# A change to a kernel

A Trainium2 kernel in Tile. Each change is traced through the code before it is run; then its result is given, and at the end why.

## The inputs

From the reference program:

~~~python
D_MODEL = 2048
BATCH = 1
SEQ = 256
DEPTH = 1
HEAD_DIM = 64
N_MIXERS = 4
GROUP_WIDTH = D_MODEL // N_MIXERS
N_HEADS = GROUP_WIDTH // HEAD_DIM
NSA_KV_HEADS = 2
NSA_GQA = N_HEADS // NSA_KV_HEADS
CMP_LEN = 32
CMP_STRIDE = 16
SLC_LEN = 64
SLC_TOP = 16
WINDOW = 512
FORCE_BONUS = 1.0e3
N_BUCKETS = 32
MAX_DISTANCE = 1024
CONV_W = 3
CHUNK = 128
Q_BLOCK = 128
D_FF = -(-8 * D_MODEL // (3 * 256)) * 256
NEG_INF = -1.0e30
A_Q_COLS = N_HEADS * HEAD_DIM
A_KV_COLS = 6 * NSA_KV_HEADS * HEAD_DIM
A_GATE_COLS = 3 * N_HEADS
B_COLS = 3 * GROUP_WIDTH
C_COLS = 2 * GROUP_WIDTH
D_COLS = 3 * GROUP_WIDTH
SPLIT_POINTS = (A_Q_COLS, A_Q_COLS + A_KV_COLS, A_Q_COLS + A_KV_COLS + A_GATE_COLS, A_Q_COLS + A_KV_COLS + A_GATE_COLS + B_COLS, A_Q_COLS + A_KV_COLS + A_GATE_COLS + B_COLS + C_COLS)
W_IN_COLS = SPLIT_POINTS[-1] + D_COLS
CHUNK_2 = 64
D_PLE = 256
EPS = 1e-6
POOL_WIDTH = D_MODEL // 2
POOL_WINDOWS = (2, 4, 8, 16)
POOL_GROUPS = len(POOL_WINDOWS)
def setup_inputs(seed=0):
    out = dict(first_inputs(seed))
    for name, value in second_inputs(seed + 1).items():
        if name != "x":
            out[name + "_2"] = value
    return out
def setup_inputs(seed=0):
    import zlib
    import numpy as np
    out = dict(_drawn_inputs(seed))
    spreads = {}
    factors = {'q_gain': 3.347,
     'k_gain': 3.217,
     'mix_norm_gain_2': 3.833,
     'q_lat_gain_2': 8.0,
     'kv_lat_gain_2': 7.998,
     'q_norm_gain_2': 8.0,
     'k_norm_gain_2': 8.0,
     'ffn_norm_gain_2': 17.016,
     'ple_norm_gain_2': 64.0}
    for name, (base, spread) in spreads.items():
        noise = np.random.default_rng([zlib.crc32(name.encode()), seed]).standard_normal(out[name].shape)
        drawn = base * np.exp(spread * noise) if base else spread * noise
        out[name] = __import__('jax').numpy.asarray(drawn.astype(out[name].dtype))
    for name, factor in factors.items():
        out[name] = (out[name] * factor).astype(out[name].dtype)
    return out
~~~

## The kernel

This version passes the check below. Parts that the changes do not touch are left out, as marked.

~~~python
import numpy as np
import concourse.bass as bass
import concourse.tile as tile
from concourse import mybir
F32 = mybir.dt.float32
F32R = mybir.dt.float32r
BF = mybir.dt.bfloat16
I32 = mybir.dt.int32
U32 = mybir.dt.uint32
AF = mybir.ActivationFunctionType
OP = mybir.AluOpType
AX = mybir.AxisListType
T = 256
D = 2048
DFF = 5632
NEG = -1.0e30
CH = 1024
GORD = [3, 2, 1, 0]
HORD = [0, 4, 1, 5, 2, 6, 3, 7]
def blocks(w):
    k, c = w.shape
    b = w.reshape(k // 128, 128, c // 128, 128).transpose(2, 0, 1, 3).reshape(-1, 8, 128, 128)
    return np.ascontiguousarray(b.transpose(0, 2, 1, 3)).reshape(-1, 128, CH)
def rows(w, n):
    k, c = w.shape
    return np.ascontiguousarray(w.reshape(k // (128 * n), n, 128, c).transpose(0, 2, 1, 3)).reshape(-1, 128, n * c)
def cols(v):
    return v.reshape(-1, 128).T
COLS = {}
CONST = {}
def rel_bucket_np(n):
    import math
    n = np.maximum(n, 0)
    nf = np.maximum(n, 1).astype(np.float32)
    large = 16 + (np.log(nf / np.float32(16)) / np.float32(math.log(64)) * np.float32(16)).astype(np.int32)
    return np.where(n < 16, n, np.minimum(large, 31))
def layout(i):
# ... lines 38 to 65 left out
    kr = w2[:, 2048:]
    a["w_lat"] = blocks(np.concatenate([w2[:, 1536:2048], w2[:, 1024:1536], kr, kr], axis=1))
    grp = lambda w: np.concatenate([w[..., g * 256:g * 256 + 256] for g in GORD], axis=-1)
    a["w_pc"] = blocks(grp(w2[:, :1024]))
    wp = i["w_pool_2"][0][GORD]
    a["w_pool"] = np.ascontiguousarray(wp.reshape(4, 2, 128, 2, 128).transpose(0, 3, 1, 2, 4).reshape(2, 8, 128, 128)
                                       .transpose(0, 2, 1, 3)).reshape(2, 128, CH)
    uq = i["w_uq_2"][0].reshape(512, 8, 192)
    a["w_uq"] = blocks(np.concatenate([uq[:, :, :128].reshape(512, 1024), uq[:, :, 128:].reshape(512, 512)], axis=1))
    ukv = i["w_ukv_2"][0].reshape(512, 8, 256)
    a["w_uk"] = blocks(np.ascontiguousarray(ukv[:, :, :128]).reshape(512, 1024))
    uv = np.ascontiguousarray(ukv[:, :, 128:]).reshape(512, 2, 512)
    a["w_uv"] = np.concatenate([rows(uv[:, j], 2) for j in range(2)], axis=0)
    wo2 = i["w_out_2"][0]
    a["w_o2a"] = blocks(grp(wo2[:1024].T).T)
# ... lines 81 to 116 left out
    for m in range(128):
        e = m % 64
        if e < 32:
            rot[m + 32, m] = -1.0
        else:
            rot[m - 32, m] = 1.0
    inv = (10000.0 ** (-np.arange(0, 64, 2) / 64.0)).astype(f)
    t = np.arange(T)
    inv16 = np.stack([1.0 / np.minimum(np.arange(16) + 1, wd) for wd in (2, 4, 8, 16)]).astype(f)
    keep = {
        "ident": np.eye(128, dtype=f),
        "iota": np.tile(r.astype(f), (128, 1)),
        "sel2": (r[:, None] // 64 == np.arange(2)[None, :]).astype(f),
        "one": np.ones((128, 1), f),
        "invf": np.tile(inv, 4)[:, None],
        "inv16": np.tile(inv16.reshape(1, 64), (128, 1)),
# ... lines 133 to 155 left out
    a["past"] = np.tile(np.where(dist < 0, f(NEG), f(0.0)).astype(f), (8, 1))
    a["cmaskb"] = np.concatenate([(r < 64).astype(f)[None, :], np.where(r >= 64, f(NEG), f(0.0)).astype(f)[None, :]], axis=1)
    return a
class Lanes:
    def __init__(self, n):
        self.lanes = [[] for _ in range(n)]
    def add(self, lane, gen):
        self.lanes[lane].append(gen)
    def step(self):
        for lane in self.lanes:
            while lane:
                try:
                    next(lane[0])
                    break
                except StopIteration:
                    lane.pop(0)
    def finish(self, which=None):
        while any(self.lanes if which is None else [self.lanes[j] for j in which]):
            self.step()
def program(tc, A, out, stage=99, dbg=None):
    nc = tc.nc
    import contextlib
    es = contextlib.ExitStack()
    pool = lambda name, bufs, **k: es.enter_context(tc.tile_pool(name=name, bufs=bufs, **k))
    const = pool("const", 1)
    big = pool("big", 10)
    rawp = pool("rawp", 4)
    hip = pool("hip", 3)
    lop = pool("lop", 3)
    accp = pool("accp", 4, space=bass.MemoryType.PSUM)
    bgA = pool("bgA", 2, space=bass.MemoryType.PSUM)
    bgO = pool("bgO", 1, space=bass.MemoryType.PSUM)
    bgN = pool("bgN", 1, space=bass.MemoryType.PSUM)
    dram = pool("scratch", 1, space=bass.MemoryType.DRAM)
    es.enter_context(tc.manual_schedule())
    V, S, G, PE, SP = nc.vector, nc.scalar, nc.gpsimd, nc.tensor, nc.sync
    def slab(name, dt=F32):
        return big.tile([128, 4096], dt, name=name, tag="big")
    class Carve:
        def __init__(self, name, dt=F32):
            self.t, self.n = slab(name, dt), 0
        def __call__(self, *shape, p=128):
            n = int(np.prod(shape))
            assert self.n + n <= 4096, (self.n, shape)
            v = self.t[:p, self.n:self.n + n]
            self.n += n
            if len(shape) > 1:
                names = "abcd"[:len(shape)]
                v = v.rearrange("p (%s) -> p %s" % (" ".join(names), " ".join(names)),
                                **{k: s for k, s in zip(names, shape)})
            return v
    def bank(p, name):
        return p.tile([128, 512], F32, name=name, tag="bank")
    order = []
    def add(name, first=0, last=None, F=CH):
        ap = A[name]
        for j in range(first, ap.shape[0] if last is None else last):
            order.append((ap[j], ap.shape[2]))
    def add_kout(name, nk, half):
        ap = A[name]
        for j in range(nk):
            order.append((ap[j * 128:(j + 1) * 128, half * CH:(half + 1) * CH], CH))
    add("w_aq"); add("w_av"); add("w_av1"); add("w_dqk"); add("w_dv"); add("w_cu"); add("w_cv"); add("w_b")
    add("w_out1"); add("w_out2")
    if stage > 1:
        add("w_gu")
        add_kout("w_down", 44, 0); add_kout("w_down", 44, 1)
    if stage > 2:
        add("w_lat"); add("w_uk"); add("w_uv"); add("w_pc", 0, 4); add("w_uq"); add("w_pc", 4); add("w_pool")
        add("w_o2a"); add("w_o2b")
    if stage > 3:
        add("w_pq"); add("w_u")
        add_kout("w_v", 128, 0); add_kout("w_v", 128, 1)
    if stage > 4:
        add("w_pp"); add("w_pg")
    st = dict(dma=0, split=0, cur=-1, blk=8)
    raw, hi, lo = {}, {}, {}
    def dma_one(part=1):
        j = int(st["dma"])
        if j < len(order):
            src, F = order[j]
            a, b = int(st["dma"] % 1 * F), int((st["dma"] % 1 + part) * F)
            if a == 0:
                raw[j] = rawp.tile([128, CH], F32, name="raw", tag="raw")
            SP.dma_start(raw[j][:, a:b], src[:, a:b])
            st["dma"] += part
    def split_one(part=1):
        j = int(st["split"])
        if j < len(order):
            F = order[j][1]
            a, b = int(st["split"] % 1 * F), int((st["split"] % 1 + part) * F)
            if a == 0:
                hi[j] = hip.tile([128, CH], F32R, name="whi", tag="whi")
                lo[j] = lop.tile([128, CH], F32R, name="wlo", tag="wlo")
            S.copy(hi[j][:, a:b], raw[j][:, a:b])
            V.tensor_sub(lo[j][:, a:b], raw[j][:, a:b], hi[j][:, a:b].bitcast(F32))
            st["split"] += part
            if b == F:
                del raw[j]
                dma_one()
    lanes = Lanes(5)
    flags = {}
    def until(name):
        while not flags.get(name):
            lanes.step()
    def next_chunk():
        if st["cur"] >= 0:
            del hi[st["cur"]], lo[st["cur"]]
            lanes.step()
        st["cur"] += 1
        while st["split"] <= st["cur"] + 2 and st["split"] < len(order):
            split_one()
        st["blk"] = 0
        return hi[st["cur"]], lo[st["cur"]]
    def next_block():
        if st["blk"] == 8:
            next_chunk()
        j = st["blk"]
        st["blk"] += 1
        c = st["cur"]
        return hi[c][:, j * 128:(j + 1) * 128], lo[c][:, j * 128:(j + 1) * 128]
    def mm3(ps, wh, wl, xh, xl, start, stop, **k):
        PE.matmul(ps, wh, xh, start=start, stop=False, **k)
        PE.matmul(ps, wh, xl, start=False, stop=False, **k)
        PE.matmul(ps, wl, xh, start=False, stop=stop, **k)
    def project(n, kb, x, done, k0=0, lag=0, ready=None):
        xh, xl = x
        pend = []
        for j in range(n):
            ps = bank(accp, "acc")
            for k in range(kb):
                wh, wl = next_block()
                mm3(ps[:, :T], wh, wl, xh[:, k0 + k], xl[:, k0 + k], k == 0, k == kb - 1)
            pend.append((j, ps))
            while pend and (ready is None or ready() or len(pend) > 3):
                if ready is not None and not ready():
                    while not ready():
                        lanes.step()
                jj, pp = pend.pop(0)
                done(jj, pp[:, :T])
        while pend:
            while ready is not None and not ready():
                lanes.step()
            jj, pp = pend.pop(0)
            done(jj, pp[:, :T])
    def project_t(widths, n_cols, x, done):
        xh, xl = x
        ps = [bank(accp, "acc") for _ in range(2)]
        nk = sum(widths)
        k = 0
        for w in widths:
            wh, wl = next_chunk()
            for j in range(w):
                h, l = wh[:, j * n_cols:(j + 1) * n_cols], wl[:, j * n_cols:(j + 1) * n_cols]
                for tt in range(2):
                    s = slice(tt * 128, tt * 128 + 128)
                    o = ps[tt][:, :n_cols]
                    PE.matmul(o, xh[:, k, s], h, start=k == 0, stop=False)
                    PE.matmul(o, xl[:, k, s], h, start=False, stop=False)
                    PE.matmul(o, xh[:, k, s], l, start=False, stop=k == nk - 1)
                k += 1
        st["blk"] = 8
        for tt in range(2):
            done(tt, ps[tt][:, :n_cols])
    def k_outer(nk, act, evac, first=None):
        parts = dict(first or {})
        seq = [(h, k) for h in range(2) for k in range(nk)]
        for n in range(2):
            if n not in parts:
                parts[n] = act(*seq[n])
        for n, (half, k) in enumerate(seq):
# ... lines 327 to 331 left out
            for j in range(8):
                wh, wl = next_block()
                o = ps[j // 2][:, (j % 2) * T:(j % 2) * T + T]
                PE.matmul(o, wh, ah, start=(k == 0 and j % 2 == 0), stop=False, skip_group_check=True)
                PE.matmul(o, wh, al, start=False, stop=False, skip_group_check=True)
                PE.matmul(o, wl, ah, start=False, stop=(k == nk - 1), skip_group_check=True)
# ... lines 338 to 340 left out
    keep = const.tile([128, nkeep], F32, name="keep")
    colt = const.tile([128, A["cols"].shape[1]], F32, name="colt")
    K = lambda n: keep[:, CONST[n][0]:CONST[n][0] + CONST[n][1]]
    C = lambda n, j=None: colt[:, COLS[n][0]:COLS[n][0] + COLS[n][1]] if j is None else \
        colt[:, COLS[n][0] + j:COLS[n][0] + j + 1]
    ident, iota, sel2, one = K("ident"), K("iota"), K("sel2"), K("one")
    rtok = const.tile([128, 2, 2], F32, name="rtok")
    rb = const.tile([128, T], F32, name="rb")
    sm = const.tile([128, 4, 64], F32, name="sm")
    acc_sq = const.tile([128, T], F32, name="acc_sq")
    sq = const.tile([128, 2, T], F32, name="sq")
    def rsqrt(v, y, z):
        G.tensor_scalar(y.bitcast(I32), v.bitcast(I32), -0.5, float(0x5f3759df), op0=OP.mult, op1=OP.add)
        for _ in range(3):
            G.tensor_mul(z, y, y)
            G.tensor_mul(z, z, v)
            G.tensor_scalar(z, z, -0.5, 1.5, op0=OP.mult, op1=OP.add)
            G.tensor_mul(y, y, z)
    def spread(dst, col):
        PE.transpose(dst, col.to_broadcast([128, 128]), ident)
    def x_norm(name, delay=0):
        flags[name] = False
        for _ in range(delay):
            yield
        p = bank(bgN, "pn")
        for tt in range(2):
            PE.matmul(p[:, tt:tt + 1], acc_sq[:, tt * 128:tt * 128 + 128], one, start=True, stop=True)
# ... lines 368 to 373 left out
        yield
        p = bank(bgN, "pn")
        for tt in range(2):
            spread(p[:, tt * 128:tt * 128 + 128], rtok[:, tt, 0:1])
        S.copy(rb, p[:, :T])
        flags[name] = True
        yield
    def part(h, l, src, gain):
        if gain is None:
            S.copy(h, src)
            (G if flags.get("gates") else V).tensor_sub(l, src, h.bitcast(F32))
        else:
            S.activation(h, src, AF.Identity, scale=gain)
            V.scalar_tensor_tensor(l, src, gain, h.bitcast(F32), op0=OP.mult, op1=OP.subtract)
    def x_block(j, x, gain, xh, xl, squares=True):
        part(xh[:, j], xl[:, j], x[:, j], gain[:, j:j + 1])
        if squares:
            x_square(j, x[:, j])
    def x_square(j, b, acc=acc_sq):
        s = sq[:, j % 2]
        if j == 0:
            S.activation(acc, b, AF.Square)
        else:
            S.activation(s, b, AF.Square)
            G.tensor_add(acc, acc, s)
    def residual(gain, xh, xl):
        def done(j, ps):
            V.tensor_add(x[:, j], x[:, j], ps)
            if j:
                x_block(j - 1, x, gain, xh, xl)
        return done
    def view3(t, n=16):
        return t[:, :n * T].rearrange("p (k t) -> p k t", t=T)
    def par(t):
        return view3(t[0]), view3(t[1])
    x = view3(slab("x"))
    xh, xl = view3(slab("xh", F32R)), view3(slab("xl", F32R))
    X = (xh, xl)
    x2 = view3(slab("x2"))
    G.memset(sm, 0.0)
    S.activation(sm[:, 3, 0:1], sm[:, 3, 0:1], AF.Square)
    p = bank(bgN, "pn")
    for _ in range(40):
        PE.matmul(p[:, :128], sm[:, 0, 0:1].bitcast(BF)[:, 0:1].to_broadcast([128, 128]), sm[:, 0:1].bitcast(BF)[:, 0, :128],
# ... lines 418 to 420 left out
    for n, (a, b) in enumerate(loads):
        SP.dma_start(x[:, a:b], A["xt"][:, a:b])
        dma_one(0.5 if n < 2 else 1)
    SP.dma_start(keep, A["keep"])
    for n, (a, b) in enumerate(loads):
        for j in range(a, b):
            x_block(j, x, C("norm_mix"), xh, xl, False)
        if n != 3:
            split_one(0.5 if n < 2 else 1)
    for j in range(0, 16, 4):
        G.tensor_mul(x2[:, j:j + 4], x[:, j:j + 4], x[:, j:j + 4])
    def x2_sum():
        for _ in range(3):
            yield
        for n in (8, 4, 2):
            V.tensor_add(x2[:, 0:n], x2[:, 0:n], x2[:, n:2 * n])
            if n == 8:
                yield
        V.tensor_add(acc_sq, x2[:, 0], x2[:, 1])
        yield
    lanes.add(0, x2_sum())
    lanes.add(0, x_norm("n1", 0))
    cA = Carve("cA")
    q, ksw, kcv, vsw = cA(4, T), cA(2, T), cA(2, T), cA(2, T)
    oa = q
    cM = Carve("cM")
    mixc = cM(A["mixc"].shape[1])
    M = lambda n: mixc[:, CONST[n][0]:CONST[n][0] + CONST[n][1]]
# ... lines 449 to 469 left out
    def bias_gen():
# ... lines 471 to 478 left out
        for _ in range(3):
# ... lines 480 to 483 left out
        scr = dram.tile([8, 512], F32, name="scr")
        G.dma_start(scr, bv)
        G.dma_start(gw, bass.AP(tensor=scr.tensor, offset=scr.offset, ap=[[1, 128], [512, 8], [1, 384]]))
        for _ in range(4):
# ... lines 488 to 493 left out
        for tt in range(2):
            p = bank(bgA, "pa")
            a0 = 159 - 128 * tt
            pv = p[:, :120].rearrange("p (h n) -> p h n", n=15)
# ... lines 498 to 502 left out
    def w1_gen():
        while not flags.get("n1"):
            yield
        G.dma_start(w1.rearrange("p i a e -> p (i a e)"), A["cmp1"])
        G.dma_start(w2.rearrange("p i d -> p (i d)"), A["cmp2"])
        G.tensor_copy(zb[:, :, :, 32:34], C("cpos").rearrange("p (i a h) -> p i a h", i=2, a=8))
        yield
    lanes.add(1, bias_gen())
    lanes.add(3, w1_gen())
    def pairs(fn, dst, tag, acc):
        banks = []
        def po(b):
            if not banks:
                banks.append(bank(bgO, "po"))
            return banks[0][:, b % 2 * T:b % 2 * T + T]
        def lane(j):
            for b in range(4):
                yield from fn(j, b, lambda b=b: po(b))
                n = flags[(tag, b)] = flags.get((tag, b), 0) + 1
                if n == 2:
                    S.copy(dst[:, b], po(b))
                    x_square(b, po(b), acc)
                    flags[(tag, "done", b)] = True
                while b and not flags.get((tag, "done", b - 1)):
                    yield
        return lane
    def group_norm(o, gain, h, l, c, wait=None, name=None, acc=None):
        while wait is not None and not flags.get(wait):
            yield
        if acc is None:
            acc = c[:, 0]
            for j in range(2):
# ... lines 535 to 538 left out
        yield
        p = bank(bgN, "pn")
        for tt in range(2):
            PE.matmul(p[:, tt:tt + 1], acc[:, tt * 128:tt * 128 + 128], one, start=True, stop=True)
# ... lines 543 to 546 left out
        yield
        p = bank(bgN, "pn")
        for tt in range(2):
            spread(p[:, tt * 128:tt * 128 + 128], sm[:, 1, 2 + tt:3 + tt])
# ... lines 551 to 558 left out
        flags[name] = True
        yield
    def a_done(j, ps):
        if j < 4:
            S.activation(sq6[:, j], ps, AF.Square)
            V.tensor_scalar(q[:, j], ps, C("q_gain"), 0.125, op0=OP.mult, op1=OP.mult)
        elif j < 6:
            S.activation(sq6[:, j], ps, AF.Square)
            V.tensor_scalar(ksw[:, j - 4], ps, C("k_gain"), None, op0=OP.mult)
        else:
            V.tensor_mul(kcv[:, j - 6], ps, rb)
    project(8, 16, X, a_done, ready=lambda: flags.get("n1"))
    def cmp_keys():
        for h in range(2):
            for g in range(2):
                G.dma_start(zz[64 * h:64 * h + 64, :, g, 0:T - h], kcv[64 * g:64 * g + 64, :, h:T])
        for _ in range(3):
# ... lines 576 to 579 left out
        yield
        p = bank(bgN, "pn")
        for i in range(2):
            for a in range(8):
                PE.matmul(p[:, 34 * i:34 * i + 34], w1[:, i, a], zb[:, i, a], start=a == 0, stop=a == 7)
        S.copy(zs, p[:, :68].rearrange("p (i n) -> p i n", i=2))
        yield
        p = bank(bgN, "pn")
        for i in range(2):
            o = p[:64, 32 * i:32 * i + 31]
# ... lines 590 to 600 left out
        yield
        p = bank(bgN, "pn")
        for g in range(2):
            PE.matmul(p[64 * g:64 * g + 64, :15], w2[:, 0], h1[:, 0, g, :15], start=True, stop=True)
# ... lines 605 to 609 left out
        yield
        p = bank(bgN, "pn")
        PE.matmul(p[:15, :2], ksq[:, :15], sel2, start=True, stop=True)
        v, y, t = sm[:15, 0, 36:38], sm[:15, 1, 36:38], sm[:15, 2, 36:38]
# ... lines 614 to 617 left out
        yield
        p = bank(bgN, "pn")
        PE.transpose(p[:, :15], widec[:15], ident[:15, :15])
        V.tensor_mul(kc[:, :15], kc[:, :15], p[:, :15])
# ... lines 622 to 624 left out
    def qk_norm():
        p = bank(bgN, "pn")
        for tt in range(2):
            for j in range(6):
# ... lines 629 to 640 left out
        for i in range(2):
# ... lines 642 to 644 left out
            yield
            p = bank(bgN, "pn")
            for tt in range(2):
                PE.transpose(p[:, tt * 128:tt * 128 + 128], wide[:, tt], ident)
# ... lines 649 to 652 left out
    def av_done(tt, ps):
        S.activation(vsw[:, tt], ps[:, :256], AF.Identity, scale=rtok[:, tt, 0:1])
        e = sm[:, 3, tt * 24:tt * 24 + 24]
        V.tensor_scalar(e, ps[:, 256:280], rtok[:, tt, 0:1], None, op0=OP.mult)
        S.activation(e, e, AF.Exp, scale=-1.0)
        V.tensor_scalar(e, e, 1.0, None, op0=OP.add)
        V.reciprocal(gate[:, tt], e)
        flags["av"] = tt == 1
    project_t([3] * 5 + [1], 280, X, av_done)
    def cmp_probs():
        while not (flags.get("kc") and flags.get("av")):
            yield
        for j in range(2):
            p = bank(bgA, "pa")
            r = slice(64 * j, 64 * j + 64)
            for tt in range(2):
# ... lines 669 to 673 left out
        P = pc[:, :, :, :15]
# ... lines 675 to 677 left out
        V.tensor_reduce(m, P, axis=AX.X, op=OP.max)
        V.tensor_sub(P, P, m[:, :, :, None].to_broadcast([128, 2, 8, 15]))
        S.activation(P, P, AF.Exp)
        yield
        V.tensor_reduce(s, P, axis=AX.X, op=OP.add)
        V.reciprocal(s, s)
        V.tensor_mul(s, s, gate[:, :, 0:24:3])
        G.tensor_mul(P, P, M("cmask").rearrange("p (t h n) -> p t h n", t=2, h=8)[:, :, :, :15])
        G.tensor_mul(P, P, s[:, :, :, None].to_broadcast([128, 2, 8, 15]))
        yield
        flags["cmp"] = True
    nt = {}
    def nsa(j, b, po):
        while not (flags.get("qk") and flags.get("av")):
            yield
        if "c" not in nt:
            nt["c"] = Carve("nsat")
        if j not in nt:
            c = nt["c"]
            nt[j] = (c(2, T), c(5, 128), c(4, 2))
        s_, pt_, ss = nt[j]
        h = 2 * b + j
        r = slice(64 * j, 64 * j + 64)
        for tt in range(2):
            ns = 128 * (tt + 1)
            u0 = 128 if tt == 0 else 0
            p = bank(bgA, "pa")
            pv = p.rearrange("p (b s) -> p b s", b=2)[:, :, :ns]
            PE.matmul(pv, q[r, b, tt * 128:tt * 128 + 128], ksw[r, :, :ns], start=True, stop=True)
            sv = s_[:, :, :ns]
            V.scalar_tensor_tensor(sv, pv, rq[:, tt, h:h + 1], bias[:, h:h + 1, u0:u0 + ns].to_broadcast([128, 2, ns]),
                                   op0=OP.mult, op1=OP.add)
            V.tensor_reduce(ss[:, 0], sv, axis=AX.X, op=OP.max)
            G.tensor_scalar(ss[:, 1], ss[:, 0], -1.0, None, op0=OP.mult)
            yield
            for i in range(2):
                S.activation(sv[:, i], sv[:, i], AF.Exp, bias=ss[:, 1, i:i + 1], accum_out=ss[:, 2, i:i + 1])
            yield
            V.reciprocal(ss[:, 3], ss[:, 2])
            V.tensor_mul(ss[:, 3], ss[:, 3], gate[:, tt, h * 3 + 1:h * 3 + 3])
            for i in range(2):
                V.tensor_scalar(sv[:, i], sv[:, i], ss[:, 3, i:i + 1], None, op0=OP.mult)
            yield
            p = bank(bgA, "pa")
            for i in range(2):
                for k in range(tt + 1):
                    PE.transpose(p[:, (i * (tt + 1) + k) * 128:(i * (tt + 1) + k) * 128 + 128],
                                 s_[:, i, k * 128:k * 128 + 128], ident)
            nn = 2 * (tt + 1)
            S.copy(pt_[:, :nn], p[:, :nn * 128].rearrange("p (a t) -> p a t", t=128))
            if not flags.get("cmp"):
                while not flags.get("cmp"):
                    yield
                for _ in range(3 * j):
                    yield
            p = bank(bgA, "pa")
            PE.transpose(p[:15, :128], pc[:, tt, h, :15], ident)
            V.tensor_copy(pt_[:15, 4], p[:15, :128])
            yield
            o = po()[r, tt * 128:tt * 128 + 128]
            PE.matmul(o, vc[:15, 64 * j:64 * j + 64], pt_[:15, 4], start=True, stop=False)
            for i in range(2):
                for k in range(tt + 1):
                    PE.matmul(o, vsw[:, k, i * 128 + j * 64:i * 128 + j * 64 + 64], pt_[:, i * (tt + 1) + k],
                              start=False, stop=(i == 1 and k == tt))
            if tt == 0:
                yield
# ... lines 745 to 747 left out
    lanes.add(2, lnsa(1))
    cD = Carve("cD")
    dq, dk, dv = cD(4, T), cD(4, T), cD(2, 512)
    od = dq
    ob = cD(4, T)
    def d_done(j, ps):
        if j < 4:
            V.scalar_tensor_tensor(dq[:, j], ps, 0.125, rb, op0=OP.mult, op1=OP.mult)
        else:
            V.tensor_mul(dk[:, j - 4], ps, rb)
    project(8, 16, X, d_done)
    def dv_done(tt, ps):
        S.activation(dv[:, tt], ps, AF.Identity, scale=rtok[:, tt, 0:1])
    project_t([2] * 8, 512, X, dv_done)
    cS = {}
    def stick(j, b, po):
        while not flags.get(("a", "done", 3)):
            yield
        if "c" not in cS:
            cS["c"] = Carve("cS")
        if j not in cS:
            c = cS["c"]
            cS[j] = (c(384), c(384), c(384))
        t1, t2, t3 = cS[j]
        h = 2 * b + j
        r = slice(64 * j, 64 * j + 64)
        pz = bank(bgA, "pa")
        PE.matmul(pz[:, 0:256], dk[r, b, 0:128], dq[r, b, :], start=True, stop=False)
        PE.matmul(pz[:, 0:128], identb, futb, start=False, stop=True)
# ... lines 777 to 785 left out
        V.scalar_tensor_tensor(t2, z, 0.0, t1, op0=OP.max, op1=OP.add)
        V.scalar_tensor_tensor(t3, z, 0.0, t1, op0=OP.min, op1=OP.subtract)
        yield
        yield
        pt = bank(bgA, "pa")
        PE.matmul(pt[:, 0:256], M("tri"), t2[:, 0:256], start=True, stop=False)
        PE.matmul(pt[:, 128:256], M("ones"), t2[:, 256:384], start=False, stop=True)
# ... lines 793 to 801 left out
    lanes.add(2, ldone(1))
    cC = Carve("cC")
    u, vt, oc, wt = cC(4, T), cC(2, 512), cC(4, T), cC(8, 128)
    G.dma_start(wt.rearrange("p h q -> p (h q)"), A["sguw"])
# ... lines 806 to 809 left out
    def u_done(j, ps):
        V.tensor_mul(u[:, j], ps, rb)
        S.activation(u[:, j], u[:, j], AF.Gelu_apprx_tanh)
    project(4, 16, X, u_done)
    def cv_done(tt, ps):
        S.activation(vt[:, tt], ps, AF.Gelu_apprx_tanh, scale=rtok[:, tt, 0:1], accum_out=ln[:, tt:tt + 1])
    project_t([2] * 8, 512, X, cv_done)
    def sgu():
        mu, va, y, z = ln[:, 0:2], ln[:, 2:4], ln[:, 4:6], ln[:, 6:8]
# ... lines 819 to 827 left out
        for b in range(4):
            p = bank(bgN, "pn")
            for j in range(2):
                for tt in range(2):
# ... lines 832 to 838 left out
            yield
    m1 = slab("m1", F32R).rearrange("p (s k t) -> p s k t", s=2, t=T)
    lanes.add(0, sgu())
    lanes.add(0, group_norm(oc, C("gg_c"), m1[:, 0, 4:8], m1[:, 1, 4:8], gtmp))
    lanes.add(0, group_norm(oa, C("gg_a"), m1[:, 0, 0:4], m1[:, 1, 0:4], gtmp, ("a", "done", 3), "ga", acc_sq))
    G.memset(zp[:, :, 0:2], 0.0)
    def b_done(j, ps):
# ... lines 846 to 850 left out
        elif k == 1:
            V.tensor_mul(bg[:, i], ps, rb)
            G.tensor_mul(zp[:, i, 2:], bg[:, i], cg[:, i])
            S.activation(cg[:, i], zp[:, i, 2:], AF.Identity, scale=w(2))
        else:
            V.tensor_mul(bg[:, i], ps, rb)
            V.scalar_tensor_tensor(cg[:, i], zp[:, i, 1:257], w(1), cg[:, i], op0=OP.mult, op1=OP.add)
# ... lines 858 to 860 left out
    until("ga")
    m2 = slab("m2", F32R).rearrange("p (s k t) -> p s k t", s=2, t=T)
    lanes.add(0, group_norm(ob, C("gg_b"), m2[:, 0, 0:4], m2[:, 1, 0:4], gtmp))
    lanes.add(0, group_norm(od, C("gg_d"), m2[:, 0, 4:8], m2[:, 1, 4:8], gtmp, ("d", "done", 3), "gd", acc_d))
    def o1_done(j, ps):
        V.tensor_add(x[:, j], x[:, j], ps)
    project(16, 8, (m1[:, 0], m1[:, 1]), o1_done)
    until("gd")
    xh, xl = view3(slab("xh", F32R)), view3(slab("xl", F32R))
    project(16, 8, (m2[:, 0], m2[:, 1]), residual(C("norm_ffn"), xh, xl))
    x_block(15, x, C("norm_ffn"), xh, xl)
# ... lines 872 to 876 left out
    lanes.add(0, x_norm("n2", 3))
    cL = Carve("cL")
    lat = cL(8, T)
    ltmp = cL(4, T)
    kr = cL(T)
    cs_ = cL(2, T)
    krr = cL(T)
    def rope_tables():
        while not flags.get("n2"):
            yield
        posi = lat[:, 0].bitcast(I32)
        G.dma_start(posi, bass.AP(tensor=A["pos"].tensor, offset=A["pos"].offset, ap=[[0, 128], [1, T]]))
# ... lines 889 to 893 left out
        def parts(v):
            c1 = float(np.float32(np.floor(v * 2.0 ** 11 / 2.0 ** np.ceil(np.log2(v))) / 2.0 ** 11 * 2.0 ** np.ceil(np.log2(v))))
            r1 = v - c1
            c2 = float(np.float32(np.floor(r1 * 2.0 ** 11 / 2.0 ** np.ceil(np.log2(r1))) / 2.0 ** 11 * 2.0 ** np.ceil(np.log2(r1))))
            return c1, c2, float(np.float32(v - c1 - c2))
# ... lines 899 to 922 left out
        flags["rope"] = True
    hT = [view3(slab("hT")) for _ in range(3)]
    hblk = lambda j: hT[j // 16][:, j % 16]
    cF = Carve("cF")
    fg, fu = cF(2, T), cF(2, T)
    def gu_done(j, ps):
        f, k = divmod(j, 2)
        i = f % 2
        if k == 0:
            V.tensor_mul(fg[:, i], ps, rb)
            S.activation(fg[:, i], fg[:, i], AF.Silu)
        else:
            V.tensor_mul(fu[:, i], ps, rb)
            G.tensor_mul(hblk(f), fg[:, i], fu[:, i])
    lanes.add(3, rope_tables())
    ring = slab("ring", F32R).rearrange("p (n s t) -> p n s t", s=2, t=T)
    def act_of(src):
        cnt = [0]
        def act(half, k):
            j = cnt[0] % 8
            cnt[0] += 1
            part(ring[:, j, 0], ring[:, j, 1], src(half, k), None)
            return ring[:, j, 0], ring[:, j, 1]
        return act
    act = act_of(lambda half, k: hblk(k))
    first = {}
    def gu_done2(j, ps):
        gu_done(j, ps)
        if j in (83, 85):
            n = (j - 83) // 2
            first[n] = act(0, n)
    project(88, 16, (xh, xl), gu_done2, ready=lambda: flags.get("n2"))
    xh, xl = view3(slab("xh", F32R)), view3(slab("xl", F32R))
    def blocks_gen(js, x, gain, xh, xl):
        for j in js:
            x_block(j, x, gain, xh, xl)
            if j % 2:
                yield
    def down_evac(half, ps):
        for i, q_ in enumerate(ps):
            j = half * 8 + 2 * i
            V.tensor_add(x[:, j:j + 2], x[:, j:j + 2], q_)
        g = blocks_gen(range(half * 8, half * 8 + 8), x, C("mix2"), xh, xl)
        if half == 0:
            lanes.add(0, g)
        else:
            for _ in g:
                pass
# ... lines 971 to 975 left out
    lanes.add(0, x_norm("n3", 3))
    cN = Carve("cN")
    qn, kn = cN(8, T), cN(8, T)
    cV = Carve("cV")
    vm, qr = cV(2, 1024), cV(4, T)
    rot = cV(128)
# ... lines 982 to 988 left out
    G.tensor_copy(cmb, cm)
    lp = slab("lp", F32R).rearrange("p (w s k t) -> p w s k t", w=2, s=2, t=T)
    def lat_done(j, ps):
        if j == 8:
            V.tensor_mul(kr, ps, rb)
            return
        V.tensor_mul(lat[:, j], ps, rb)
        if j == 3:
            lanes.add(0, group_norm(lat[:, 0:4], C("kvlat"), lp[:, 1, 0], lp[:, 1, 1], ltmp, None, "kv"))
        if j == 7:
            lanes.add(0, group_norm(lat[:, 4:8], C("qlat"), lp[:, 0, 0], lp[:, 0, 1], ltmp, None, "ql"))
    project(9, 16, (xh, xl), lat_done, ready=lambda: flags.get("n3"))
    cP = slab("cP")
    xp = cP[:, :4 * 272].rearrange("p (k t) -> p k t", t=272)
    pa = cP[:, 4 * 272:6 * 272].rearrange("p (k t) -> p k t", t=272)
    pb = cP[:, 6 * 272:8 * 272].rearrange("p (k t) -> p k t", t=272)
    pd = cP[:, 8 * 272:8 * 272 + 512].rearrange("p (k t) -> p k t", t=T)
    sq2 = cP[:, 8 * 272 + 512:8 * 272 + 1536].rearrange("p (k t) -> p k t", t=T)
    G.memset(xp[:, :, 0:16], 0.0)
    dl = slab("dl", F32R).rearrange("p (s k t) -> p s k t", s=2, t=T)
    def window(n):
        g = GORD[n]
        w = 2 << g
        i = (n % 2) * 2
        src = xp[:, i:i + 2]
        cur, o, step = src, 0, 1
        bufs = [pa, pb]
        for lv in range(g + 1):
            nxt = bufs[lv % 2]
            m = 272 - (2 * step - 1)
            G.tensor_add(nxt[:, :, 2 * step - 1:], cur[:, :, 2 * step - 1:], cur[:, :, step - 1:272 - step])
            cur = nxt
            step *= 2
            yield
        if g:
            yield
        x0 = src[:, :, 16:]
        V.scalar_tensor_tensor(pd, cur[:, :, 16:], 1.0 / w, x0, op0=OP.mult, op1=OP.subtract)
        iv = K("inv16")[:, 16 * g:16 * g + 16][:, None, :].to_broadcast([128, 2, 16])
        t = other = bufs[(g + 1) % 2][:, :, 16:32]
        G.tensor_mul(t, cur[:, :, 16:32], iv)
        G.tensor_sub(pd[:, :, 0:16], t, x0[:, :, 0:16])
        yield
        S.copy(dl[:, 0, 2 * n:2 * n + 2], pd)
        if g:
            yield
        V.tensor_sub(dl[:, 1, 2 * n:2 * n + 2], pd, dl[:, 0, 2 * n:2 * n + 2].bitcast(F32))
        flags["win"] = n
    def pc_done(base):
        def f(j, ps):
            j += base
            V.tensor_mul(xp[:, j % 4, 16:], ps, rb)
            if j % 2:
                lanes.add(4, window(j // 2))
        return f
    def ss_mm(dst, s, rhs):
        for tt in range(2):
            PE.matmul(dst[:, tt], s[:, tt * 128:tt * 128 + 128], rhs, start=True, stop=True)
    pend_ss = []
    def uq_done(j, ps):
        s = sq2[:, j % 4]
        S.activation(s, ps, AF.Square)
        if j < 8:
            V.tensor_scalar(qn[:, j], ps, C("qn"), float(192 ** -0.5), op0=OP.mult, op1=OP.mult)
        else:
            V.tensor_scalar(qr[:, j - 8], ps, C("qr"), float(192 ** -0.5), op0=OP.mult, op1=OP.mult)
        pend_ss.append((s, 0 if j < 8 else 1, j if j < 8 else j - 8))
        if len(pend_ss) > 2:
            ss_one()
    pss = bank(bgO, "po")
    pssv = pss[:, :48].rearrange("p (k t n) -> p k t n", k=3, t=2)
    def ss_one():
        s, kind, j = pend_ss.pop(0)
        if kind == 1:
            ss_mm(pssv[:, 1, :, 2 * j:2 * j + 2], s, sel2)
        else:
            ss_mm(pssv[:, kind, :, j:j + 1], s, one)
    def rope(t, gained):
        p = bank(bgN, "pn")
        PE.matmul(p[:, :T], rot, t, start=True, stop=True)
        V.tensor_mul(rtmp, p[:, :T], cs_[:, 1])
        G.tensor_mul(t, t, cs_[:, 0])
        G.tensor_add(t, t, rtmp)
    def uk_done(j, ps):
        s = sq2[:, j % 4]
        S.activation(s, ps, AF.Square)
        V.tensor_scalar(kn[:, j], ps, C("kn"), None, op0=OP.mult)
        pend_ss.append((s, 2, j))
        if len(pend_ss) > 2:
            ss_one()
    def kr_gen():
        while not flags.get("ql"):
            yield
        s = lat[:64, 0]
        S.activation(s, kr[:64], AF.Square)
        V.tensor_scalar(krr, kr, C("kr"), None, op0=OP.mult)
        yield
        for tt in range(2):
            PE.matmul(pss[:, 48 + tt:49 + tt], s[:, tt * 128:tt * 128 + 128], one[:64], start=True, stop=True)
        while not flags.get("rope"):
            yield
        rope(krr, None)
        yield
    def uv_done(c):
        def f(tt, ps):
            S.copy(vm[:, tt, c * 512:c * 512 + 512], ps)
        return f
    until("kv")
    project(8, 4, (lp[:, 1, 0], lp[:, 1, 1]), uk_done)
    lanes.add(0, kr_gen())
    for c in range(2):
        project_t([2, 2], 512, (lp[:, 1, 0], lp[:, 1, 1]), uv_done(c))
    project(2, 16, (xh, xl), pc_done(0))
    until("ql")
    project(12, 4, (lp[:, 0, 0], lp[:, 0, 1]), uq_done)
    while pend_ss:
        ss_one()
    lanes.finish([0])
    def q_gen():
        V.tensor_copy(ssq, pssv)
        V.tensor_copy(sskr, pss[:, 48:50])
        q_, k_ = ssq[:, 0], ssq[:, 2]
        G.tensor_add(q_, q_, ssq[:, 1])
        for tt in range(2):
            G.tensor_scalar(ssq[:, 1, tt], k_[:, tt], sskr[:, tt:tt + 1], None, op0=OP.add)
        a = ssq[:, 0:2].rearrange("p a b c -> p (a b c)")
        G.tensor_scalar(a, a, 1.0 / 192, 1e-6, op0=OP.mult, op1=OP.add)
        rsqrt(a, rkq.rearrange("p a b c -> p (a b c)"), sm[:, 2, 0:32])
        yield
        for j in range(4):
            rope(qr[:, j], None)
            yield
            flags[("qr", j)] = True
    lanes.add(0, q_gen())
    mt = {}
    def mla(lane, h):
        b, j = divmod(h, 2)
        while not flags.get(("qr", b)):
            yield
        if "c" not in mt:
            mt["c"] = Carve("mlat")
        if lane not in mt:
            c = mt["c"]
            mt[lane] = (c(384), c(3, 128), c(T), c(4, 2))
        s_, pt_, rbs, ss = mt[lane]
        rq_, rk_ = rkq[:, 0], rkq[:, 1]
        r = slice(64 * j, 64 * j + 64)
        p = bank(bgN, "pn")
        for tt in range(2):
            spread(p[:, tt * 128:tt * 128 + 128], rk_[:, tt, h:h + 1])
        S.copy(rbs, p[:, :T])
        yield
        p = bank(bgA, "pa")
        for tt in range(2):
            ns = 128 * (tt + 1)
            o = p[:, tt * 128:tt * 128 + ns]
            t = slice(tt * 128, tt * 128 + 128)
            PE.matmul(o, qn[:, h, t], kn[:, h, :ns], start=True, stop=False)
            PE.matmul(o, qr[r, b, t], krr[r, :ns], start=False, stop=False)
            PE.matmul(p[:, tt * 128 + ns - 128:tt * 128 + ns], cmb[:, :128], cmb[:, 128:], start=False, stop=True)
        V.tensor_mul(s_[:, 0:128], p[:, 0:128], rbs[:, 0:128])
        V.tensor_mul(s_[:, 128:384], p[:, 128:384], rbs)
        for tt in range(2):
            sv = s_[:, tt * 128:tt * 128 + 128 * (tt + 1)]
            V.tensor_reduce(ss[:, 0, tt:tt + 1], sv, axis=AX.X, op=OP.max)
        G.tensor_mul(ss[:, 1], ss[:, 0], rq_[:, :, h])
        G.tensor_scalar(ss[:, 1], ss[:, 1], -1.0, None, op0=OP.mult)
        yield
        for tt in range(2):
            sv = s_[:, tt * 128:tt * 128 + 128 * (tt + 1)]
            S.activation(sv, sv, AF.Exp, scale=rq_[:, tt, h:h + 1], bias=ss[:, 1, tt:tt + 1], accum_out=ss[:, 2, tt:tt + 1])
        yield
        V.reciprocal(ss[:, 3], ss[:, 2])
        for tt in range(2):
            sv = s_[:, tt * 128:tt * 128 + 128 * (tt + 1)]
            V.tensor_scalar(sv, sv, ss[:, 3, tt:tt + 1], None, op0=OP.mult)
        yield
        p = bank(bgA, "pa")
        for k in range(3):
            PE.transpose(p[:, k * 128:k * 128 + 128], s_[:, k * 128:k * 128 + 128], ident)
        S.copy(pt_, p[:, :384].rearrange("p (a t) -> p a t", t=128))
        yield
        o = bank(bgO, "po")
        PE.matmul(o[:, 0:128], vm[:, 0, h * 128:h * 128 + 128], pt_[:, 0], start=True, stop=True)
        for k in range(2):
            PE.matmul(o[:, 128:256], vm[:, k, h * 128:h * 128 + 128], pt_[:, 1 + k], start=k == 0, stop=k == 1)
        part(m3[:, 0, h], m3[:, 1, h], o[:, :T], None)
        yield
    def mla_lane(lane):
        for _ in range(2 * lane):
            yield
        for h in range(lane, 8, 3):
            yield from mla(lane, h)
        flags[("mla", lane)] = True
    m3 = slab("m3", F32R).rearrange("p (s k t) -> p s k t", s=2, t=T)
    for j in range(3):
        lanes.add(j + 1, mla_lane(j))
    project(6, 16, (xh, xl), pc_done(2))
    m2 = slab("m2", F32R).rearrange("p (s k t) -> p s k t", s=2, t=T)
    def pool_done(j, ps):
        part(m2[:, 0, j], m2[:, 1, j], ps, C("pool_scale", j))
    for g in range(4):
        while flags.get("win", -1) < g:
            lanes.step()
        project(2, 2, (dl[:, 0, 2 * g:2 * g + 2], dl[:, 1, 2 * g:2 * g + 2]), lambda j, ps, g=g: pool_done(2 * g + j, ps))
    def oo_done(j, ps):
        V.tensor_add(x[:, j], x[:, j], ps)
    project(16, 8, (m2[:, 0], m2[:, 1]), oo_done)
    for j in range(3):
        until(("mla", j))
    xh, xl = view3(slab("xh", F32R)), view3(slab("xl", F32R))
    project(16, 8, (m3[:, 0], m3[:, 1]), residual(C("ffn2"), xh, xl))
    x_block(15, x, C("ffn2"), xh, xl)
    if stage == 3:
        SP.dma_start(out["x"], x)
        es.close()
        return
    lanes.add(0, x_norm("n4", 3))
    xs = dram.tile([128, 16, T], F32, name="xs")
    G.dma_start(xs, x)
    cK = Carve("cK")
    subk, qring, eg = cK(8, 2, 128), cK(2, T), cK(2, 3, 128)
    G.dma_start(subk.rearrange("p h s n -> p (h s n)"), A["subk"])
    sc = slab("sc").rearrange("p (t h s n) -> p t h s n", t=2, h=8, s=2)
    cT = Carve("cT")
    xt_ = cT(2, T)
    cand, oh = cT(2, 16, 16), cT(2, 2, 16, 16)
    vv, ii, iif = cT(2, 2, 16), cT(2, 2, 16).bitcast(U32), cT(2, 2, 16)
    vs, ci, cf, c1, gs = cT(2, 16), cT(2, 16).bitcast(U32), cT(2, 16), cT(2, 2, 16), cT(2, 4)
    e1T, e2T, gT = sq[:, 0], sq[:, 1], acc_sq
    yh, yl = view3(slab("yh", F32R)), view3(slab("yl", F32R))
    def renorm():
        while not flags.get("n4"):
            yield
        for j in range(16):
            t = xt_[:, j % 2]
            V.tensor_mul(t, x[:, j], rb)
            part(yh[:, j], yl[:, j], t, C("ffn2", j))
            yield
        flags["y"] = True
    lanes.add(1, renorm())
    def pq_done(j, ps):
        h, s = divmod(j, 2)
        qv = qring[:, s]
        V.tensor_mul(qv, ps, rb)
        pend_sc.append((h, s))
        if len(pend_sc) > 1:
            score()
    pend_sc = []
    def score():
        h, s = pend_sc.pop(0)
        p = bank(bgA, "pa")
        for tt in range(2):
            PE.matmul(p[:, tt * 128:tt * 128 + 128], qring[:, s, tt * 128:tt * 128 + 128], subk[:, h, s], start=True, stop=True)
        S.copy(sc[:, :, h, s], p[:, :256].rearrange("p (t n) -> p t n", t=2))
        flags[("sc", h)] = flags.get(("sc", h), 0) + 1
    LOW = -3.0e38
    def top16(items):
# ... lines 1247 to 1260 left out
    def topk():
        for h in range(8):
            while flags.get(("sc", h), 0) < 2:
                yield
            both = [(tt, s) for tt in range(2) for s in range(2)]
# ... lines 1266 to 1297 left out
        for tt in range(2):
            p = bank(bgN, "pn")
            for k in range(3):
                PE.transpose(p[:, k * 128:k * 128 + 128], eg[:, tt, k], ident)
# ... lines 1302 to 1305 left out
    lanes.add(2, topk())
    project(16, 16, (xh, xl), pq_done, ready=lambda: flags.get("n4"))
    while pend_sc:
        score()
    until("y")
    act_s = {}
    QACT = (1, 4, 6)
    def gates(half):
        while not (flags.get("topk") and flags.get(("u", half))):
            yield
        c = Carve("gq%d" % half)
        Q, P = c(2, 8, 64).bitcast(BF), c(2, 8, 96).bitcast(BF)
        iob, gp, gd = c(64).bitcast(BF), c(T, 2).bitcast(BF)[:, :, 0:3], c(2, T)
# ... lines 1319 to 1328 left out
        def slots(i, t0, ks):
            for k in ks:
                t = t0 + k
                q_ = Q[:, i, k]
                if k in QACT:
                    S.activation(q_, iob, AF.Abs, bias=ne2[:, t:t + 1])
                    S.activation(q_, q_, AF.Relu, scale=-1.0, bias=one)
                else:
                    G.tensor_scalar(q_, iob, e2T[:, t:t + 1], None, op0=OP.is_equal)
                V.scalar_tensor_tensor(P[:, i, k].rearrange("p (g n) -> p g n", g=3),
                                       iob[:, i0:i0 + 64][:, None, :].to_broadcast([128, 3, 64]), e1T[:, t:t + 1],
                                       gp[:, t][:, :, None].to_broadcast([128, 3, 64]), op0=OP.is_equal, op1=OP.mult)
        def products(i):
            p = bank(bgA, "pa")
            for k in range(8):
                for g in range(3):
                    PE.matmul(p[:, k * 64:k * 64 + 64], Q[:, i, k], P[:, i, k, g * 64:g * 64 + 64], start=g == 0, stop=g == 2)
            return p
        def apply(p, t0):
            pv = p.rearrange("p (t i) -> p i t", t=8)
            for a in range(4):
                v = act_s[half * 4 + a][:, :, t0:t0 + 8]
                V.tensor_mul(v, v, pv[:, 16 * a:16 * a + 16])
# ... lines 1352 to 1368 left out
    def u_act(j, ps):
        if j % 16 == 0:
            act_s[j // 16] = view3(slab("A%d" % (j // 16)))
        S.activation(act_s[j // 16][:, j % 16], ps, AF.Gelu_apprx_tanh)
        if j % 64 == 63:
            flags[("u", j // 64)] = True
    project(128, 16, (yh, yl), u_act)
    ring = slab("ring", F32R).rearrange("p (n s t) -> p n s t", s=2, t=T)
    xb = {}
    def load_x():
        if "x" not in xb:
            xb["x"] = view3(slab("x"))
            G.dma_start(xb["x"], xs)
    def a_src(half, k):
# ... lines 1383 to 1386 left out
        if (half, k) == (1, 40):
            xb["h"], xb["l"] = view3(slab("xh", F32R)), view3(slab("xl", F32R))
            lanes.add(0, blocks_gen(range(8), xb["x"], C("ple"), xb["h"], xb["l"]))
        if (half, k) == (1, 90):
            cE = xb["c"] = Carve("cE")
            pf = cE(2, T)
            G.dma_start(pf, A["pt"])
            pl = xb["p"] = slab("pl", F32R).rearrange("p (s k t) -> p s k t", s=2, t=T)
            lanes.add(0, p_parts(pf, pl))
        return act_s[k // 16][:, k % 16]
    def p_parts(pf, pl):
        yield
        yield
        for k in range(2):
            part(pl[:, 0, k], pl[:, 1, k], pf[:, k], None)
            yield
        flags["pl"] = True
    def v_evac(half, ps):
        x_ = xb["x"]
        for i, q_ in enumerate(ps):
            j = half * 8 + 2 * i
            V.tensor_add(x_[:, j:j + 2], x_[:, j:j + 2], q_)
        if half:
            lanes.add(0, blocks_gen(range(8, 16), x_, C("ple"), xb["h"], xb["l"]))
# ... lines 1411 to 1421 left out
    def pp_done(j, ps):
        S.copy(pp[:, j], ps)
    project(16, 2, (pl[:, 0], pl[:, 1]), pp_done)
    def g_done(j, ps):
        t = gt5[:, j % 4]
        V.tensor_mul(t, ps, rb)
        S.activation(t, t, AF.Sigmoid)
        V.tensor_mul(t, t, pp[:, j])
        V.tensor_add(t, t, x[:, j])
        SP.dma_start(out["x"][:, j], t)
# ... lines 1432 to 1434 left out
def kernel(**inputs):
    import concourse.bacc as bacc
    from concourse.bass_utils import run_bass_kernel_spmd
    arrays = layout(inputs)
    nc = bacc.Bacc("TRN2", target_bir_lowering=False, num_devices=1)
    A = {n: nc.dram_tensor(n, a.shape, mybir.dt.from_np(a.dtype), kind="ExternalInput").ap() for n, a in arrays.items()}
    o = nc.dram_tensor("out", (128, 16, T), F32, kind="ExternalOutput").ap()
    with tile.TileContext(nc) as tc:
        program(tc, A, {"x": o})
    r = run_bass_kernel_spmd(nc, [arrays], core_ids=[0])
    y = r.results[0]["out"]
    return np.ascontiguousarray(y.transpose(2, 1, 0)).reshape(1, T, D)
~~~

## The check

Each version is built for the chip and then run in the instruction-level simulator with its race detector on. The run must end, and the outputs must be finite and agree with the reference within bounds. A version can fail by a data race, a semaphore race, a deadlock, NaN or inf, wrong values, a read of memory that it has not written, or a refusal by the build. The simulator fills memory that was never written with NaN and refuses most reads of bytes that still belong to an earlier tile. Tile gives a tile its slot at its first write; tiles of one tag take their slots in the order in which the code first writes them, while other ready work may be reordered; a deadlock over slots is found when the kernel is built. The race detector takes semaphore waits and drains, with what follows from them, as order. Queue order serves between TensorE's matmuls and transposes, except in the row-tile case below; on another engine it does not order a compute instruction's write after an earlier compute instruction's read, whatever the distance. It also counts as data races, when nothing orders them, two engines on one PSUM bank and 32-partition quadrant, reads included; two matmuls from different row tiles of one tiling mode into one bank and quadrant; and two Pool instructions in which different Q7 cores both read or both write the same 16 partitions, the cores being counted from each operand's start partition. A wait on an engine's compute instruction covers its earlier compute instructions. Most reads of SBUF or PSUM bytes last written under another tensor's name are refused, padding included.

## Change 1, to the kernel above

~~~diff
--- before.py
+++ after.py
@@ -192,8 +192,8 @@
     def slab(name, dt=F32):
         return big.tile([128, 4096], dt, name=name, tag="big")
     class Carve:
-        def __init__(self, name, dt=F32):
-            self.t, self.n = slab(name, dt), 0
+        def __init__(self, name, dt=F32, t=None):
+            self.t, self.n = slab(name, dt) if t is None else t, 0
         def __call__(self, *shape, p=128):
             n = int(np.prod(shape))
             assert self.n + n <= 4096, (self.n, shape)
@@ -221,7 +221,7 @@
         add("w_gu")
         add_kout("w_down", 44, 0); add_kout("w_down", 44, 1)
     if stage > 2:
-        add("w_lat"); add("w_uk"); add("w_uv"); add("w_pc", 0, 4); add("w_uq"); add("w_pc", 4); add("w_pool")
+        add("w_lat"); add("w_uk"); add("w_uv", 0, 2); add("w_pc", 0, 4); add("w_uq"); add("w_pc", 4); add("w_uv", 2); add("w_pool")
         add("w_o2a"); add("w_o2b")
     if stage > 3:
         add("w_pq"); add("w_u")
@@ -708,7 +708,7 @@
             V.scalar_tensor_tensor(sv, pv, rq[:, tt, h:h + 1], bias[:, h:h + 1, u0:u0 + ns].to_broadcast([128, 2, ns]),
                                    op0=OP.mult, op1=OP.add)
             V.tensor_reduce(ss[:, 0], sv, axis=AX.X, op=OP.max)
-            G.tensor_scalar(ss[:, 1], ss[:, 0], -1.0, None, op0=OP.mult)
+            V.tensor_scalar(ss[:, 1], ss[:, 0], -1.0, None, op0=OP.mult)
             yield
             for i in range(2):
                 S.activation(sv[:, i], sv[:, i], AF.Exp, bias=ss[:, 1, i:i + 1], accum_out=ss[:, 2, i:i + 1])
@@ -1019,8 +1019,7 @@
             G.tensor_add(nxt[:, :, 2 * step - 1:], cur[:, :, 2 * step - 1:], cur[:, :, step - 1:272 - step])
             cur = nxt
             step *= 2
-            yield
-        if g:
+        for _ in range((1, 2, 2, 3)[g]):
             yield
         x0 = src[:, :, 16:]
         V.scalar_tensor_tensor(pd, cur[:, :, 16:], 1.0 / w, x0, op0=OP.mult, op1=OP.subtract)
@@ -1064,7 +1063,7 @@
         else:
             ss_mm(pssv[:, kind, :, j:j + 1], s, one)
     def rope(t, gained):
-        p = bank(bgN, "pn")
+        p = bank(bgA, "pa")
         PE.matmul(p[:, :T], rot, t, start=True, stop=True)
         V.tensor_mul(rtmp, p[:, :T], cs_[:, 1])
         G.tensor_mul(t, t, cs_[:, 0])
@@ -1096,8 +1095,7 @@
     until("kv")
     project(8, 4, (lp[:, 1, 0], lp[:, 1, 1]), uk_done)
     lanes.add(0, kr_gen())
-    for c in range(2):
-        project_t([2, 2], 512, (lp[:, 1, 0], lp[:, 1, 1]), uv_done(c))
+    project_t([2, 2], 512, (lp[:, 1, 0], lp[:, 1, 1]), uv_done(0))
     project(2, 16, (xh, xl), pc_done(0))
     until("ql")
     project(12, 4, (lp[:, 0, 0], lp[:, 0, 1]), uq_done)
@@ -1126,7 +1124,7 @@
         while not flags.get(("qr", b)):
             yield
         if "c" not in mt:
-            mt["c"] = Carve("mlat")
+            mt["c"] = Carve("mlat", t=cL.t[:, :13 * T])
         if lane not in mt:
             c = mt["c"]
             mt[lane] = (c(384), c(3, 128), c(T), c(4, 2))
@@ -1151,8 +1149,7 @@
         for tt in range(2):
             sv = s_[:, tt * 128:tt * 128 + 128 * (tt + 1)]
             V.tensor_reduce(ss[:, 0, tt:tt + 1], sv, axis=AX.X, op=OP.max)
-        G.tensor_mul(ss[:, 1], ss[:, 0], rq_[:, :, h])
-        G.tensor_scalar(ss[:, 1], ss[:, 1], -1.0, None, op0=OP.mult)
+        V.scalar_tensor_tensor(ss[:, 1], ss[:, 0], -1.0, rq_[:, :, h], op0=OP.mult, op1=OP.mult)
         yield
         for tt in range(2):
             sv = s_[:, tt * 128:tt * 128 + 128 * (tt + 1)]
@@ -1168,6 +1165,8 @@
             PE.transpose(p[:, k * 128:k * 128 + 128], s_[:, k * 128:k * 128 + 128], ident)
         S.copy(pt_, p[:, :384].rearrange("p (a t) -> p a t", t=128))
         yield
+        while h >= 4 and not flags.get("uv"):
+            yield
         o = bank(bgO, "po")
         PE.matmul(o[:, 0:128], vm[:, 0, h * 128:h * 128 + 128], pt_[:, 0], start=True, stop=True)
         for k in range(2):
@@ -1184,6 +1183,8 @@
     for j in range(3):
         lanes.add(j + 1, mla_lane(j))
     project(6, 16, (xh, xl), pc_done(2))
+    project_t([2, 2], 512, (lp[:, 1, 0], lp[:, 1, 1]), uv_done(1))
+    flags["uv"] = True
     m2 = slab("m2", F32R).rearrange("p (s k t) -> p s k t", s=2, t=T)
     def pool_done(j, ps):
         part(m2[:, 0, j], m2[:, 1, j], ps, C("pool_scale", j))
~~~

### Trace

1. The diff in order.
- `Carve` gains `t=None`.
- Weight order: `w_uv` chunks 0–1 stay, and 2 onward move behind the second part of `w_pc`.
- `nsa`: the negation of `ss[:, 0]` goes from G to V.
- `window`: the per-level yield goes, and a fixed count follows the adds.
- `rope`: its bank moves from `bgN` to `bgA`.
- The `uv` loop becomes `uv_done(0)` only.
- `mlat` is carved from `cL.t[:, :13 * T]` instead of a new "big" slab.
- `mla`: two G ops become one V `scalar_tensor_tensor`.
- `mla`: heads ≥ 4 wait on `flags["uv"]` before taking `bgO`.
- `project_t(..., uv_done(1))` and the flag come after `project(6, 16, ..., pc_done(2))`.

2. `Carve`: `self.t, self.n = slab(name, dt) if t is None else t, 0` parses as (conditional, 0). Existing calls are unaffected. With `t` given, the assert still allows 4096 while the view has 3328 columns. Demand: one lane is `c(384), c(3, 128), c(T), c(4, 2)` = 384+384+256+8 = 1032, and three lanes make 3096. That is below 3328, so no slice leaves the view.

3. Weight order against consumption. `rows(uv[:, j], 2)` turns each 512×512 half into 2 chunks of 2·512 = 1024 columns, so `add("w_uv", 0, 2)` is j=0 and `add("w_uv", 2)` is j=1.
Consumption: `w_lat` is 9·16 = 144 blocks = 18 chunks; uk is 32 blocks = 4; uv(0) is 2 `next_chunk`; pc(0) is 2·16 = 32 blocks = 4, matching `add("w_pc", 0, 4)`; uq is 48 = 6; pc(2) is 96 = 12, the remaining chunks 4..15; uv(1) is 2; then pool. Every project counted here ends on a chunk boundary, so `blk` is 8 when `project_t` begins. Stream and readers agree chunk by chunk.

4. `nsa`: `V.tensor_scalar(ss[:, 1], ss[:, 0], -1.0, None, op0=OP.mult)` is an fp32 SBUF op, legal on V. Its input comes from the `V.tensor_reduce` just before, and the Trainium skill (VectorE) says a same-engine read after write needs a semaphore. Both accesses name the same tile, so Tile records the dependency and emits the wait. The same holds for `S.activation(... bias=ss[:, 1, i:i + 1])`.

5. `window`: do the fewer yields let a producer overwrite rows still to be read? Yields before completion: g=3, 7 before and 3+1+1 = 5 now; g=2, 6 and 4; g=1, 5 and 4; g=0, 2 and 2. Each window is emitted no later than before in steps.
`pc_done` writes `xp[:, j % 4, 16:]`: j=4 reuses rows of window 0, which was queued before `until("ql")` and six uq chunks. Window 1 is queued after local chunk 4 of pc(2). Row 2 is rewritten at j=6, after chunk 10; the reads of `x0` are emitted on its third step. Windows share lane 4, hence `pa`, `pb`, `pd` are used in turn.
The adds for g=3 run xp→pa→pb→pa→pb. Level `step` writes from column 2·step−1 and reads the previous buffer from step−1, exactly its first written column: no unwritten read. All G operands start at partition 0, so each Q7 core keeps to its own partitions, and Tile orders the read-after-write pairs.

6. `rope` on `bgA` (2 banks): could another generator hold both across a yield? In `mla` each `p = bank(bgA, "pa")` is written and read out before the next yield; `rope` also takes and drains its bank inside one step. The printed `score` does the same later. `p[:, :T]` is written by a K=128 matmul and only those columns are read by `V.tensor_mul(rtmp, p[:, :T], cs_[:, 1])`. No bank is held by something later in program order.

7. `mlat` inside `cL`. Layout: `lat` 0–2047, `ltmp` 2048–3071, `kr` 3072–3327, `cs_` 3328–3839, `krr` 3840–4095. The carve reaches 3096: it covers `lat`, `ltmp` and the first 24 columns of `kr`, but neither `cs_` nor `krr`, which `rope` and `mla` still read.
Are the old contents dead? The kv and ql norms and `kr_gen` are on lane 0, and `lanes.finish([0])` drains it. `kr_gen` contains the last printed reads: `S.activation(s, kr[:64], AF.Square)`, `V.tensor_scalar(krr, kr, ...)`, and the matmuls on `s = lat[:64, 0]`. `rope_tables`, partly left out, uses `lat[:, 0]` for positions; `kr_gen` waits on its final `flags["rope"] = True`. `mla` waits on `("qr", b)`, set by `q_gen`, which is added afterwards.
So every new write follows in program order, and since it is the same tile, Tile makes WAR waits. Writes precede reads in each lane: `rbs` by `S.copy`, `s_` by `V.tensor_mul` over 0:384, `ss[:, 0]` by both reductions, `pt_` by the copy. The tensor name is the same throughout.

8. Slots of "big" (10). `lp` now lives past pc(2). Live at `mla`'s first output: x, xh, xl, cL, cN, cV, lp, cP, dl, m3 = 10. Before the change `mlat` stood where `lp` now stands, after `lp`'s last read in uq; the exchange is one for one. `m2` is first written in `pool_done`, after pc(2) has read xh and xl for the last time, so a slot frees from earlier instructions. `m3`'s first write needs no release that depends on itself. No slot cycle appears.

9. `V.scalar_tensor_tensor(ss[:, 1], ss[:, 0], -1.0, rq_[:, :, h], ...)`: (max·−1)·rq, shapes [128, 2] each, `rq_` stepping 8. The sign and value match the old pair. Both SBUF inputs start at partition 0, so the different-quadrant hang in the Trainium skill (VectorE) does not arise.

10. The `uv` wait. Head h reads `vm[:, :, h*128:...]`: h<4 lies in columns 0–511 written by `uv_done(0)`, h≥4 in 512–1023 by `uv_done(1)`. Lane 0 runs 0,3,6; lane 1 runs 1,4,7; lane 2 runs 2,5, so 4, 5 and 6 may stall. The wait stands before `o = bank(bgO, "po")`, and `pt_` is private to the lane, so nothing shared is held.
The flag is set in the main program, which does not wait on `mla` until `until(("mla", j))`, later. `lp[:, 1]` is not rewritten in between: the ql norm writes `lp[:, 0, ...]`. `project_t` takes two of four `accp` banks and `S.copy` drains them.

11. No hunk left a fault. The riskiest access is the overlay of `mlat` on `lat`, `ltmp` and `kr`; `lanes.finish([0])` before `lanes.add(0, q_gen())`, together with the `("qr", b)` wait, closes it, and 3096 < 3328 keeps `cs_` and `krr` intact. The forecast is that the version will pass, with small doubt for the lines left out in `rope_tables` and `group_norm`.

Verdict before the run: it passes the check (chance of passing: 90 in 100).

### Result

The version passed the check.

## Why change 1 passed

A near version deadlocked:

~~~text
DeadlockException: Deadlock detected!
Tile po_14772 (needed by I-14773, InstMatmult from kernel.py::1173) is waiting for a slot of tag 'bank' of pool 'bgO' (bufs=1); all of that tag's slots are held by po_14766.
Tile m3_14430 (needed by I-14770, InstTensorCopy from kernel.py::383) is waiting for a slot of tag 'big' of pool 'big' (bufs=10); all of that tag's slots are held by cL_4687, cN_13185, cP_13813, cV_13186, dl_13815, lp_13190, mlat_14525, x_93, xh_10292, xl_10293.
[cut]
~~~

From that version to this one:

~~~diff
--- before.py
+++ after.py
@@ -193,6 +193,6 @@
         return big.tile([128, 4096], dt, name=name, tag="big")
     class Carve:
-        def __init__(self, name, dt=F32):
-            self.t, self.n = slab(name, dt), 0
+        def __init__(self, name, dt=F32, t=None):
+            self.t, self.n = slab(name, dt) if t is None else t, 0
         def __call__(self, *shape, p=128):
             n = int(np.prod(shape))
@@ -709,5 +709,5 @@
                                    op0=OP.mult, op1=OP.add)
             V.tensor_reduce(ss[:, 0], sv, axis=AX.X, op=OP.max)
-            G.tensor_scalar(ss[:, 1], ss[:, 0], -1.0, None, op0=OP.mult)
+            V.tensor_scalar(ss[:, 1], ss[:, 0], -1.0, None, op0=OP.mult)
             yield
             for i in range(2):
@@ -1020,6 +1020,5 @@
             cur = nxt
             step *= 2
-            yield
-        if g:
+        for _ in range((1, 2, 2, 3)[g]):
             yield
         x0 = src[:, :, 16:]
@@ -1126,5 +1125,5 @@
             yield
         if "c" not in mt:
-            mt["c"] = Carve("mlat")
+            mt["c"] = Carve("mlat", t=cL.t[:, :13 * T])
         if lane not in mt:
             c = mt["c"]
@@ -1151,6 +1150,5 @@
             sv = s_[:, tt * 128:tt * 128 + 128 * (tt + 1)]
             V.tensor_reduce(ss[:, 0, tt:tt + 1], sv, axis=AX.X, op=OP.max)
-        G.tensor_mul(ss[:, 1], ss[:, 0], rq_[:, :, h])
-        G.tensor_scalar(ss[:, 1], ss[:, 1], -1.0, None, op0=OP.mult)
+        V.scalar_tensor_tensor(ss[:, 1], ss[:, 0], -1.0, rq_[:, :, h], op0=OP.mult, op1=OP.mult)
         yield
         for tt in range(2):
~~~

The tightest place is the ten slots of `big`. Moving `project_t([2, 2], 512, (lp[:, 1, 0], lp[:, 1, 1]), uv_done(1))` behind the second `pc_done` project keeps `lp` alive while `mla` first writes `m3`. In the near version `mlat` was a slab of its own: its message lists exactly ten holders, `cL`, `cN`, `cP`, `cV`, `dl`, `lp`, `mlat`, `x`, `xh`, `xl`, and `m3_14430`, needed by I-14770, was an eleventh. The holder `po_14766` was likely the bank that I-14770 copies into `m3`; I-14773, a matmul, waited for that bank. The message is cut there; likely the TensorE work that would release `xh`, `xl` and `lp` sat behind it.

`Carve("mlat", t=cL.t[:, :13 * T])`, with the optional `t` in `Carve`, removes one slab, so `m3` is the tenth. The overlay is safe because `lanes.finish([0])` issues the printed last reads of `lat`, `ltmp` and `kr` before `lanes.add(0, q_gen())`, `mla` waits for `("qr", b)`, and 3 × 1032 = 3096 columns stop short of `cs_` at 3328. The same tile lets Tile add the waits.

The deciding rule, ten slots with a slot taken at first write, comes from the code, the rules of the check and the message. A build deadlock leaves no program for a chip.

The trace in hindsight. Step 8 decided it: ten live slabs with `m3`, and `mlat` no longer among them; step 7 showed that the overlay which saves the slot is safe. Recounted: 1032 per lane, 3096 in all, `cs_` from 3328, and the chunk and yield counts of steps 3 and 5 agree with the code. Step 7 rested partly on `rope_tables` and `group_norm`, whose lines are partly left out. The pass settles for the checker the doubt about those lines, the `bgA` move in `rope` and the window rewrites. Step 8 did not say that one slab more would deadlock; the near run shows it.

To carry over. When a change moves a tile's last reader later, count the slots of its tag at the next first write; if an overlay pays for the extra slot, check that every old reader of those bytes is issued first and that the overlay stops short of live data.
